# A change to a kernel

A Trainium2 kernel in Tile. Each change is traced through the code before it is run; then its result is given, and at the end why.

## The inputs

From the reference program:

~~~python
D_MODEL = 1024
BATCH = 1
SEQ = 256
DEPTH = 2
GRID_W = 64
CTX_LEN = 256
WIN_H = 8
WIN_W = 16
HD_A = 64
H_A = D_MODEL // 2 // HD_A
H_B = 4
DV_B = D_MODEL // 2 // H_B
DK_B = DV_B // 2
MLSTM_CHUNK = 64
HD_C = 128
H_C = D_MODEL // HD_C
KV_C = max(H_C // 4, 1)
Q_BLOCK = 128
ROPE_THETA = 10000.0
N_EXPERTS = 16
N_GROUPS = 4
EXP_PER_GROUP = N_EXPERTS // N_GROUPS
TOP_K = 2
D_FF_EXPERT = D_MODEL // 2
N_EVEN = (DEPTH + 1) // 2
N_ODD = DEPTH // 2
D_MIX = H_A * HD_A + H_B * DV_B
SIZES_EVEN = (H_A * HD_A, H_A * HD_A, H_A * HD_A,
              H_B * DK_B, H_B * DK_B, H_B * DV_B, H_B * DV_B, 4 * H_B)
D_IN_EVEN = sum(SIZES_EVEN)
SIZES_ODD = (H_C * HD_C, KV_C * HD_C, KV_C * HD_C)
D_IN_ODD = sum(SIZES_ODD)
EPS = 1e-6
NEG_BIG = -1e30
N_HEADS = 8
HEAD_DIM = 128
N_KV_HEADS = 2
ROPE_FRACTION_DIV = 4
ROPE_THETA_2 = 500000.0
IDX_HEADS = 8
IDX_DIM = 64
TOPK_MAX = 256
CONF_WIDTH = D_MODEL
CONF_KERNEL = 31
SC_WIDTH = D_MODEL
SC_KERNEL = 3
FFN_DIM = 2816
def setup_inputs(seed=0):
    out = dict(first_inputs(seed))
    for name, value in second_inputs(seed + 1).items():
        if name != "x":
            out[name + "_2"] = value
    return out
def setup_inputs(seed=0):
    import zlib
    import numpy as np
    out = dict(_drawn_inputs(seed))
    spreads = {}
    factors = {'na_q_norm_g': 8.0,
     'na_k_norm_g': 7.615,
     'na_rpb': 8.0,
     'gqa_q_norm_g': 5.25,
     'gqa_k_norm_g': 5.199,
     'q_norm_g_2': 5.98,
     'k_norm_g_2': 5.862,
     'conf_conv_b_2': 4.98,
     'conf_ln_b_2': 8.0,
     'ffn_conv_b_2': 4.958}
    for name, (base, spread) in spreads.items():
        noise = np.random.default_rng([zlib.crc32(name.encode()), seed]).standard_normal(out[name].shape)
        drawn = base * np.exp(spread * noise) if base else spread * noise
        out[name] = __import__('jax').numpy.asarray(drawn.astype(out[name].dtype))
    for name, factor in factors.items():
        out[name] = (out[name] * factor).astype(out[name].dtype)
    return out
~~~

## The kernel

This version passes the check below. Parts that the changes do not touch are left out, as marked.

~~~python
from contextlib import ExitStack
import numpy as np
import concourse.bass as bass
import concourse.tile as tile
from concourse import mybir
F32 = mybir.dt.float32
F32R = mybir.dt.float32r
BF = mybir.dt.bfloat16
I32 = mybir.dt.int32
AF = mybir.ActivationFunctionType
ALU = mybir.AluOpType
AX = mybir.AxisListType
PSUM = bass.MemoryType.PSUM
P = 128
D = 1024
KD = D // P
# ... lines 17 to 19 left out
class Core:
    def __init__(self, tc, ctx, ins):
        self.tc, self.nc, self.ins = tc, tc.nc, ins
        nc = self.nc
        pool = lambda name, bufs, **kw: ctx.enter_context(tc.tile_pool(name=name, bufs=bufs, **kw))
        self.held = []
        self.splits = []
        self.between = None
# ... lines 28 to 39 left out
        self.ident = c.tile([P, P], F32, name="ident")
# ... lines 41 to 46 left out
        for L in range(2):
# ... lines 48 to 52 left out
    def acc(self, name="acc"):
        return self.acc_p.tile([P, 512], F32, name=name, tag="acc")
    def ps(self, name="ps"):
        return self.ps_p.tile([P, 512], F32, name=name, tag="ps")
    def raw(self, more=None):
        self.turn = (self.turn + 1) % (self.RAW + (self.MORE if more else 0))
        if self.turn < self.RAW:
            return self.raw_p.tile([P, 2, 512], F32, name="raw", tag="raw")
        return more.tile([P, 2, 512], F32, name="rawm", tag="rawm", bufs=self.MORE)
    def load(self, src, n):
        raw = self.raw()
        self.nc.sync.dma_start(raw[:, :, :n], src.rearrange("(k p) n -> p k n", p=P))
        return raw
    def split_w(self, raw, n=512):
        nc = self.nc
        h = self.wh_p.tile([P, 2, 512], F32R, name="wh", tag="wh")
# ... lines 69 to 87 left out
    def lin_tok(self, x, w, n, tiles, outs, raws=None):
# ... lines 89 to 94 left out
    def lin_feat(self, x, w, n, T, out, t0=0, raws=None):
        nk = w.shape[0] // P
        for k0, h, l in self.chunks(w, n, raws):
            for j in range(n // P):
                o, first = out(j)
# ... lines 100 to 120 left out
    def split(self, h, l, src, scale=None):
        nc = self.nc
        if scale is None:
            nc.scalar.copy(h, src)
            nc.vector.tensor_tensor(l, src, h, op=ALU.subtract)
        else:
            nc.scalar.activation(h, src, AF.Copy, scale=scale)
            return nc.vector.scalar_tensor_tensor(l, src, scale, h, op0=ALU.mult, op1=ALU.subtract)
    def transpose(self, out, in_):
        n = in_.partition_size() if hasattr(in_, "partition_size") else in_.shape[0]
        self.nc.tensor.transpose(out, in_, self.ident[:n, :n])
    def rsqrt_small(self, out, ms, n):
        self.nc.gpsimd.tensor_tensor(out, ms, self.mhalf[:, :n], op=ALU.pow)
class Stats:
# ... lines 135 to 140 left out
    def gather(self, x, i=0, place=None):
# ... lines 142 to 144 left out
        last = nc.scalar.activation(sq.rearrange("p (n w) -> p n w", w=256), x, AF.Square)
# ... lines 146 to 151 left out
    def settle(self):
# ... lines 153 to 155 left out
        for i, sq in self.sq.items():
            half = sq[:, :256]
            if sq.shape[1] > 256:
                last = nc.vector.tensor_tensor(half, half, sq[:, 256:], op=ALU.add)
# ... lines 160 to 200 left out
NF = FF // P
# ... lines 202 to 204 left out
    at, n = {}, 0
    for name, w in (("n1", 8), ("cw", 8 * TAPS), ("cb", 8), ("lg", 8), ("lb", 8), ("sw", 24), ("n2", 8), ("qk", 2),
                    ("fw", 3 * 2 * NF), ("fb", 2 * NF)):
        at[name] = (n, w)
# ... lines 209 to 219 left out
def block2_layer(c, L, x, xs, w, st, out=None):
    nc, tc = c.nc, c.tc
    T = 256
    at, ncol = cols2()
# ... lines 224 to 240 left out
                t = s.tile([P, T], F32, name="nt", tag="nt", bufs=3)
# ... lines 242 to 247 left out
        c.between = lambda: next(steps, None)
    def finish(steps):
        c.between = None
        for _ in steps:
            pass
    with ExitStack() as ctx:
# ... lines 254 to 267 left out
        def conv_in(j):
            first = j == 0
# ... lines 270 to 349 left out
        ps = c.ps()
# ... lines 351 to 471 left out
        oh, ol = c.pair2()
        for k in range(0, 8, 2):
            c.split(oh[:, k:k + 2, :], ol[:, k:k + 2, :], qT[:, k:k + 2, :])
        gt = gates(1)
        branch(gt, (oh, ol), w["w_attn_out"], False)
        for k in range(0, 8, 4):
            y = conf[:, k:k + 4, :]
            for tap in range(TAPS):
# ... lines 480 to 483 left out
                for i in range(4):
                    wv = g("cw", (k + i) * TAPS + tap)
                    if tap == 0:
                        nc.scalar.activation(y[:, i, :], src[:, i, :], AF.Identity, bias=g("cb", k + i), scale=wv)
# ... lines 488 to 495 left out
        def norm_steps():
# ... lines 497 to 504 left out
            nc.scalar.activation(mu, tot[:, :T], AF.Copy, scale=1.0 / D)
            yield
            lst = Stats(c)
            for k in range(0, KD, 2):
                nc.vector.tensor_tensor(conf[:, k:k + 2, :], conf[:, k:k + 2, :],
                                        mu.unsqueeze(1).to_broadcast((P, 2, T)), op=ALU.subtract)
# ... lines 511 to 514 left out
            for k in range(KD):
                t_ = s.tile([P, T], F32, name="nt", tag="nt", bufs=3)
                nc.vector.scalar_tensor_tensor(t_, conf[:, k, :], g("lg", k), r, op0=ALU.mult, op1=ALU.mult)
                z = conf[:, k, :]
                nc.scalar.activation(z, t_, AF.Silu, bias=g("lb", k))
                c.split(ch[:, k, :], cl[:, k, :], z)
# ... lines 521 to 529 left out
        for k in range(0, KD, 2):
            c.split(mh[:, k:k + 2, :], ml[:, k:k + 2, :], mg[:, k:k + 2, :], scale=0.5)
# ... lines 532 to 539 left out
    with ExitStack() as ctx:
        s = ctx.enter_context(c.tmp_pool(name=f"f2_{L}"))
        h, rb, steps = normed("n2", st, "rb")
        rb2 = rb.unsqueeze(1).to_broadcast((P, 2, T))
        fh = s.tile([P, NF, T], F32R, name="fh")
        fl = s.tile([P, NF, T], F32R, name="fl")
        def conv(ps, dst, f0, first):
            u = s.tile([P, 2, T + 2], F32, name="u", tag="u", bufs=2)
            nc.gpsimd.memset(u[:, :, :2], 0.0)
            if first:
# ... lines 550 to 553 left out
            for i in range(2):
                f = f0 + i
                nc.scalar.activation(dst[:, i, :], ps[:, i, :], AF.Identity, bias=g("fb", f), scale=g("fw", 3 * f + 2))
# ... lines 557 to 559 left out
        for j0 in range(0, NF, 4):
# ... lines 561 to 563 left out
            first = j0 == 0
            if first:
                stepwise(steps)
            ba = c.lin_feat2(xs if first else h, w["w_up"][:, c0:c0 + n], n)
            for b in range(n // 256):
                t_ = s.tile([P, 2, T], F32, name="ga", tag="ga", bufs=4)
                conv(ba[b], t_, j0 + 2 * b, first)
                gs.append(t_)
            ba = c.lin_feat2(xs if first else h, w["w_up"][:, FF + c0:FF + c0 + n], n)
            if first:
                finish(steps)
            for b in range(n // 256):
                va = s.tile([P, 2, T], F32, name="va", tag="va", bufs=2)
                conv(ba[b], va, NF + j0 + 2 * b, first)
                th = s.tile([P, 2, T], F32, name="fth", tag="fth", bufs=2)
                nc.scalar.activation(th, gs[b], AF.Silu)
                nc.vector.tensor_tensor(th, th, va, op=ALU.mult)
                k = j0 + 2 * b
                c.split(fh[:, k:k + 2, :], fl[:, k:k + 2, :], th)
        if out is not None:
            xt = to_token_major(c, s, x)
            for j in range(2):
                cols = slice(j * 512, j * 512 + 512)
                ba = [c.acc(), c.acc()]
                c.lin_tok((fh, fl), w["w_down"][:, cols], 512, (0, 1), ba)
# ... lines 589 to 593 left out
        for j in range(2):
            ba = c.lin_feat2((fh, fl), w["w_down"][:, j * 512:(j + 1) * 512], 512)
            for b in range(2):
                k = 4 * j + 2 * b
                nc.vector.tensor_tensor(x[:, k:k + 2, :], x[:, k:k + 2, :], ba[b], op=ALU.add)
                scaled(c, xs, x, c.n1[:, L + 1, :], (k, k + 1))
                (st.gather_later if j else st.gather)(x[:, k:k + 2, :])
    return xs, st
def block2_consts(c, pool):
    nc = c.nc
    c.const2 = pool
    part = lambda n: pool.tile([P, KD, 256], F32R, name=n, tag=n)
    c.pair2 = lambda: (part("bh"), part("bl"))
    bh = part("bh")
# ... lines 608 to 611 left out
    return bh, part("bl")
# ... lines 613 to 622 left out
def to_token_major(c, pool, x):
    nc = c.nc
    out = []
    for t in range(2):
        xt = pool.tile([P, D], F32, name=f"xt{t}")
# ... lines 628 to 632 left out
        out.append(xt)
# ... lines 634 to 636 left out
def silu_cols(c):
# ... lines 638 to 642 left out
    th = c.b1.tile([P, KD, 2], F32, name="cth")
    nc.scalar.activation(th, cv, AF.Tanh, scale=0.5)
    nc.vector.tensor_scalar(th, th, 0.5, 0.5, op0=ALU.mult, op1=ALU.add)
    nc.vector.tensor_tensor(cs[:, :, :2], th, cv, op=ALU.mult)
    c.cs = cs
class Mods:
    def __init__(self, c, L):
        self.c, self.L = c, L
        self.m = c.b1.tile([P, 48, 2], F32, name=f"mod{L}")
        self.b = c.b1.tile([P, 48], F32, name=f"adab{L}")
        c.nc.sync.dma_start(self.b, c.ins[f"adab_{L}"])
    def part(self, sc, bank, slots=()):
        c, nc = self.c, self.c.nc
        w = c.ins["ada_w"][self.L]
        o = bank()
        for k in range(KD):
# ... lines 659 to 662 left out
            for g in range(4):
                nc.tensor.matmul(o[32 * g:32 * g + 32, :], c.cs[:, k, :], raw[g // 2][:, g % 2, :], start=k == 0,
                                 stop=k == KD - 1, skip_group_check=True)
# ... lines 666 to 674 left out
        bias = self.b[:, 16 * sc:16 * sc + 16].rearrange("p (g j) -> p g j", g=4)
        for r in range(2):
            nc.vector.tensor_tensor(dst[:, :, :, r], src[:, :, :, r], bias, op=ALU.add)
# ... lines 678 to 680 left out
    def scale(self, name, i, gain):
        nc = self.c.nc
        a = self.c.b1.tile([P, KD, 2], F32, name=f"{name}{self.L}")
# ... lines 684 to 687 left out
def modulate(c, s, segs, A, mods, shift, put, ring=None):
    for k in range(KD):
        for i, (x, r, rstd) in enumerate(segs):
            if ring is None:
                t = s.tile([P, 256], F32, name="nt", tag="nt", bufs=3)
            else:
                t = ring[:, (k * len(segs) + i) % ring.shape[1], :]
            ins = c.nc.vector.scalar_tensor_tensor(t, x[:, k, :], A[:, k, r:r + 1], rstd, op0=ALU.mult, op1=ALU.mult)
            put(i, k, t, mods.col(shift, k, r))
    return ins.ins
def modulate_split(c, s, segs, A, mods, h):
    nc = c.nc
    def put(i, k, t, b):
        hv, lv = (v[:, k, 256 * i:256 * i + 256] for v in h)
        nc.scalar.activation(hv, t, AF.Identity, bias=b)
        nc.vector.scalar_tensor_tensor(lv, t, b, hv, op0=ALU.add, op1=ALU.subtract)
    modulate(c, s, segs, A, mods, 0, put)
def modulate_normed(c, s, segs, A, mods, h):
    nc = c.nc
    for k, (xn, r, t0) in ((k, seg) for k in range(KD) for seg in segs):
        hv, lv = (v[:, k, t0:t0 + 256] for v in h)
        a, b = A[:, k, r:r + 1], mods.col(0, k, r)
        nc.scalar.activation(hv, xn[:, k, :], AF.Identity, bias=b, scale=a)
        t = s.tile([P, 256], F32, name="nt", tag="nt", bufs=2)
        nc.vector.tensor_scalar(t, xn[:, k, :], a, b, op0=ALU.mult, op1=ALU.add)
        nc.vector.tensor_tensor(lv, t, hv, op=ALU.subtract)
def softmax_rows(c, s, pr, ps, n, scale=None):
# ... lines 715 to 720 left out
    nc.scalar.activation(pr[:, :n], ps[:, :n], AF.Exp, bias=mx, scale=1.0 if scale is None else scale, accum_out=sm)
    nc.vector.reciprocal(sm, sm)
    nc.vector.tensor_scalar(pr[:, :n], pr[:, :n], sm, None, op0=ALU.mult)
def even_mixer(c, s, h, nMr, gq, xl, xc, mods, ada):
    nc, ins = c.nc, c.ins
    W = ins["even_w_in"]
    c.between = lambda: ada(1)
# ... lines 728 to 738 left out
    banks = [c.acc() for _ in range(4)]
# ... lines 740 to 745 left out
    c.split(wgh, wgl, wg)
    o = c.acc()
# ... lines 748 to 750 left out
    nc.scalar.activation(G, o, AF.Identity, bias=cst[:, 2:3])
    ps = c.ps()
# ... lines 753 to 758 left out
    for o, c0 in ((pi, 0), (pf, 64)):
        for p in range(4):
            nc.tensor.matmul(o[0:32, p * P:(p + 1) * P], Gt[:, p, c0:c0 + 32], c.ident, start=True, stop=True,
                             skip_group_check=True)
            nc.tensor.matmul(o[32:64, p * P:(p + 1) * P], Gt[:, order[p], c0 + 32:c0 + 64], rev, start=True,
                             stop=True, skip_group_check=True)
# ... lines 765 to 770 left out
    nc.scalar.activation(e1, e1, AF.Ln, bias=c.ones[:R, 0:1])
# ... lines 772 to 784 left out
    for p in range(4):
        xq = t2((P, 3, R))
        ps = c.ps()
        for i in range(3):
            nc.tensor.transpose(ps[:, i * R:(i + 1) * R], q3[i][:, p * P:(p + 1) * P], c.ident[:R, :R])
# ... lines 790 to 793 left out
    ps = c.ps()
# ... lines 795 to 799 left out
    banks = [c.acc() for _ in range(4)]
# ... lines 801 to 812 left out
    for dst, c0, gain in ((qaT, 0, gqs), (kaT, 512, cst[:, 1:2])):
        banks = [c.acc() for _ in range(4)]
# ... lines 815 to 818 left out
        for t in range(4):
# ... lines 820 to 827 left out
            nc.vector.tensor_tensor(qn, qn, m.unsqueeze(2).to_broadcast((P, 8, 64)), op=ALU.mult)
            qns.append(qn)
        late = dst, qns, gain
    va = s.tile([P, 4, 512], F32, name="va", tag="va")
    banks = [c.acc() for _ in range(4)]
# ... lines 833 to 838 left out
    for hd in range(4):
        ada(2)
        r0 = 64 * (hd % 2)
        if hd % 2 == 0:
            qs, ks = (s.tile([P, 2, 512], F32R, name=n, tag="t4", bufs=3) for n in ("mqs", "mks"))
            for v, j in ((qs, hd // 2), (ks, 2 + hd // 2)):
                c.split(v[:, 0, :], v[:, 1, :], mqk[:, j, :])
        qT, kT = qs[r0:r0 + 64], ks[r0:r0 + 64]
        nb = []
        for d in range(2):
            b = c.ps()
            nc.tensor.matmul(b, c.ident[:8, 4 * d + hd:4 * d + hd + 1].to_broadcast((8, P)), nMr, start=True, stop=True)
            nb.append(b)
        PT = {}
        for jt in range(4):
            i0 = 0 if jt < 2 else 256
            S = c.acc()
            c.mm3(S[:, i0:], [kT[:, a, jt * P:(jt + 1) * P] for a in (0, 1)], [qT[:, a, i0:] for a in (0, 1)], True, True)
            for d in range(2):
# ... lines 858 to 862 left out
                bias = gq[:, jt, 0, 4 * d + hd:4 * d + hd + 1]
                dg = slice(jt * P, (jt + 1) * P)
                nc.vector.tensor_tensor(E[:, dg], nb[d][:, dg], tri[:, d, :], op=ALU.add)
                nc.scalar.activation(E[:, dg], E[:, dg], AF.Exp, bias=bias)
                for a, b in rest:
                    nc.scalar.activation(E[:, a:b], nb[d][:, a:b], AF.Exp, bias=bias)
# ... lines 869 to 873 left out
        for it in range(4):
            num = c.acc()
            for d in range(2):
                js = need[d][it]
                for j in js:
                    p0 = it * P - (0 if j < 2 else 256)
                    nc.tensor.matmul(num[:, 129 * d:129 * d + 129], PT[d, j][:, p0:p0 + P], mv[:, j, hd, :],
# ... lines 881 to 883 left out
            nc.vector.scalar_tensor_tensor(dn, nv[:, :, 128], -1.0, gq[:, it, 2, hd:hd + 5:4], op0=ALU.mult,
# ... lines 885 to 887 left out
            hv = hm[:, it, hd, :]
# ... lines 889 to 891 left out
    banks = [c.acc() for _ in range(4)]
# ... lines 893 to 898 left out
    for t in range(4):
# ... lines 900 to 906 left out
        for hd in range(4):
            nc.vector.scalar_tensor_tensor(y[:, hd, :], hm[:, t, hd, :], m[:, hd:hd + 1], mg_g[:, hd * P:(hd + 1) * P],
# ... lines 909 to 911 left out
        ps = c.ps()
        for j in range(4):
            c.transpose(ps[:, j * P:(j + 1) * P], y[:, j, :])
        c.split(cat[0][:, 4:8, t * P:(t + 1) * P], cat[1][:, 4:8, t * P:(t + 1) * P],
                ps.rearrange("p (j q) -> p j q", q=P), scale=0.5)
    for hp in range(4):
        ada(1)
        qk = s.tile([P, 4, 512], F32R, name="naqk", tag=("mv", "hm")[hp % 2])
        for i, v in enumerate((qaT, kaT)):
            c.split(qk[:, 2 * i, :], qk[:, 2 * i + 1, :], v[:, hp, :])
        for seg in (1, 0):
            nk = 4 if seg else 2
            po = c.ps()
            for i in range(2):
                hd = 2 * hp + i
                r0 = 64 * i
                if seg:
                    bias = t2((P, 2, 256), "nab")
                    nc.sync.dma_start(bias, ins["e_rpb"][hd])
                pT = t4((P, 4, 2, P), "pT")
                for tq in range(2):
                    q0 = 256 * seg + tq * P
                    ps = c.acc()
                    c.mm3(ps[:, :nk * P], [qk[r0:r0 + 64, a, q0:q0 + P] for a in (0, 1)],
                          [qk[r0:r0 + 64, a, :nk * P] for a in (2, 3)], True, True)
                    if seg:
                        nc.vector.tensor_tensor(ps[:, 256:], ps[:, 256:], bias[:, tq, :], op=ALU.add)
# ... lines 939 to 944 left out
                for b in range(nk):
                    nc.tensor.matmul(po[r0:r0 + 64, :256], va[:, b, hd * 64:hd * 64 + 64],
                                     pT[:, b].rearrange("p t q -> p (t q)"), start=b == 0, stop=b == nk - 1,
                                     skip_group_check=True)
            t0 = 256 * seg
            c.split(cat[0][:, hp, t0:t0 + 256], cat[1][:, hp, t0:t0 + 256], po[:, :256])
    c.between = None
    ada(upto=24)
    st = Stats(c)
    for j in range(2):
        banks = [c.acc() for _ in range(4)]
        c.lin_feat(cat, ins["even_w_out"][:, j * 512:(j + 1) * 512], 512, 512, lambda i: (banks[i], True))
        for i in range(4):
            k = 4 * j + i
            for x, r, t0 in ((xc, 1, 0), (xl, 0, 256)):
                nc.vector.scalar_tensor_tensor(x[:, k, :], banks[i][:, t0:t0 + 256], mods.col(2, k, r), x[:, k, :],
# ... lines 961 to 963 left out
NE, FE = 16, 512
LATE = 2
AHEAD = 5
def rest_of_experts(c, s, L, segs, mods, hd, oh, wk, pk, overi, nt):
    nc, tc, ins = c.nc, c.tc, c.ins
    T = nt * P
    w1, w3, w2 = (ins[n][L] for n in ("exp_w1", "exp_w3", "exp_w2"))
    rest_d = c.dram.tile([NE, T], F32, name=f"rest{L}")
    flag = nc.values_load(overi[0:1, 0:1], min_val=0, max_val=1)
    with tc.If(flag > 0):
        rest = s.tile([P, nt, NE], F32, name="rest", tag="beats")
        part = s.tile([P, nt, NE], F32, name="restp", tag="rank")
        w = s.tile([P, 2, nt], F32, name="restw")
        nc.vector.tensor_scalar(w, pk, float(P), None, op0=ALU.is_ge)
        nc.vector.tensor_tensor(w, wk, w, op=ALU.mult)
        for k in range(2):
            nc.vector.tensor_tensor(part if k else rest, oh[:, k], w[:, k].unsqueeze(2).to_broadcast((P, nt, NE)),
                                    op=ALU.mult)
        nc.vector.tensor_tensor(rest, rest, part, op=ALU.add)
# ... lines 983 to 989 stand in the diff
            wc = s.tile([P, nt], F32, name="restc")
            nc.sync.dma_start(wc, rest_d[bass.ds(e, 1), :].rearrange("o (t p) -> p (o t)", p=P))
            for t in range(nt):
                row = s.tile([P, D], F32, name="resth", tag="xt", bufs=2)
                nc.sync.dma_start(row, hd[t * P:(t + 1) * P, :])
                hT = s.tile([P, KD, P], F32, name="resthT", tag="xt", bufs=2)
                for j in range(2):
                    ps = c.ps()
                    for i in range(4):
                        c.transpose(ps[:, i * P:(i + 1) * P], row[:, (4 * j + i) * P:(4 * j + i + 1) * P])
                    nc.vector.tensor_copy(hT[:, 4 * j:4 * j + 4, :], ps.rearrange("p (i q) -> p i q", q=P))
# ... lines 1001 to 1007 stand in the diff
                nc.scalar.activation(f, a, AF.Tanh, scale=0.5)
                nc.vector.scalar_tensor_tensor(f, f, 1.0, a, op0=ALU.add, op1=ALU.mult)
                nc.vector.scalar_tensor_tensor(f, f, 0.5, b, op0=ALU.mult, op1=ALU.mult)
                ps = c.ps()
                for i in range(4):
                    c.transpose(ps[:, i * P:(i + 1) * P], f[:, i * P:(i + 1) * P])
                fT = s.tile([P, 4, P], F32, name="restt", tag="xt", bufs=2)
                nc.vector.tensor_copy(fT, ps.rearrange("p (i q) -> p i q", q=P))
                x, r = segs[t // 2]
                t0 = (t % 2) * P
# ... lines 1018 to 1024 stand in the diff
                    y = s.tile([P, FE], F32, name="resty", tag="xt", bufs=2)
                    nc.scalar.activation(y, o, AF.Copy, scale=wc[:, t:t + 1])
                    ps = c.ps()
                    for i in range(4):
                        c.transpose(ps[:, i * P:(i + 1) * P], y[:, i * P:(i + 1) * P])
                    for i in range(4):
                        k = 4 * j + i
                        nc.vector.scalar_tensor_tensor(x[:, k, t0:t0 + P], ps[:, i * P:(i + 1) * P], mods.col(5, k, r),
                                                       x[:, k, t0:t0 + P], op0=ALU.mult, op1=ALU.add)
def zeros(c, L, T, zero):
    nc = c.nc
    yd = c.dram.tile([2 * T, D], F32, name=f"yd{L}")
    nc.gpsimd.memset(zero, 0.0)
    for i in range(2 * T // P):
        nc.sync.dma_start(yd[i * P:(i + 1) * P, :].rearrange("p (a n) -> p a n", a=2),
                          zero.unsqueeze(1).to_broadcast((P, 2, 512)))
    return yd
def moe(c, s, L, segs, mods, A, st, yd, later):
    nc, tc, ins = c.nc, c.tc, c.ins
    T = 256 * len(segs)
    nt = T // P
    w1, w3, w2 = (ins[n][L] for n in ("exp_w1", "exp_w3", "exp_w2"))
    c.MORE = 20 if later else 19
    rw = s.tile([P, KD, 32], F32, name="rw")
    nc.sync.dma_start(rw, ins["m_rw"])
    mc = s.tile([P, 2 * NE + 12 + 2 * P], F32, name="mc")
    nc.sync.dma_start(mc, ins["m_cst"])
    rb = mc[:, 0:NE]
    tokp = mc[:, NE:NE + 12].rearrange("p (a t) -> p a t", a=3)
    slot = mc[:, NE + 12:NE + 12 + P]
    pick = mc[:, NE + 12 + 2 * P:]
    cr = c.ps()
    for k in range(KD):
# ... lines 1058 to 1069 stand in the diff
    rstds = st.rstd(0, len(segs))
    made = []
# ... lines 1072 to 1084 stand in the diff
    nc.vector.tensor_copy(ub, mc[:, NE + 12 + P:NE + 12 + 2 * P])
    ob = s.tile([P, P], BF, name="ob")
    nc.gpsimd.memset(ob, 1.0)
    small = lambda n, *w, dt=F32: s.tile([P, *w, nt, NE], dt, name=n)
    beats = s.tile([P, nt * 4, 16], F32, name="beats")
    nc.gpsimd.memset(beats, 0.0)
    sc, sl = small("sc"), small("sl")
    known = nc.scalar.activation(sc, lg[:, :nt * NE].rearrange("p (t e) -> p t e", e=NE), AF.Tanh, scale=0.5).ins
    hd = c.dram.tile([T, D], F32, name=f"hd{L}")
    xts = []
    for t in range(nt):
# ... lines 1096 to 1106 stand in the diff
    tt = nc.vector.tensor_tensor
    nc.vector.tensor_scalar(sc, sc, 0.5, 0.5, op0=ALU.mult, op1=ALU.add)
    tt(sl, sc, rb.unsqueeze(1).to_broadcast((P, nt, NE)), op=ALU.add)
    pr = sl.rearrange("p t (g a b) -> p (t g) a b", a=2, b=2)
    hi = s.tile([P, nt * 4, 2], F32, name="hi")
    tt(hi, pr[:, :, :, 0], pr[:, :, :, 1], op=ALU.max)
# ... lines 1113 to 1127 left out
    tt(fg, fg, fh2.rearrange("p t h -> p (t h)").unsqueeze(2).to_broadcast((P, nt * 2, 2)), op=ALU.mult)
# ... lines 1129 to 1131 left out
    for e, f, op in ((2, 0, ALU.is_ge), (0, 2, ALU.is_gt)):
        tt(ab[:, :, e:e + 2, f:f + 2], v[:, :, f:f + 2].unsqueeze(2).to_broadcast(shp),
           v[:, :, e:e + 2].unsqueeze(3).to_broadcast(shp), op=op)
# ... lines 1135 to 1139 left out
    oh = small("oh", 2)
    g16 = lambda a: a.rearrange("p t (g e) -> p (t g) e", g=4)
    fgb = fg.rearrange("p h b -> p (h b)").unsqueeze(2).to_broadcast((P, nt * 4, 4))
    nc.vector.scalar_tensor_tensor(g16(both), rank, 1.5, fgb, op0=ALU.is_lt, op1=ALU.mult)
    for k in range(2):
        nc.vector.scalar_tensor_tensor(g16(oh[:, k]), rank, float(k), fgb, op0=ALU.is_equal, op1=ALU.mult)
    pp = c.ps()
    for t in range(nt + 1):
        for j in range(min(t + 1, nt)):
            nc.tensor.matmul(pp[:, t * NE:(t + 1) * NE], ub if j == t else ob, both[:, j, :], start=j == 0,
                             stop=j == min(t, nt - 1), skip_group_check=True)
    q0 = s.tile([P, nt], F32, name="q0")
    nc.vector.scalar_tensor_tensor(q0, pp[:, 0:nt * NE:NE], 1.0, both[:, :, 0], op0=ALU.add, op1=ALU.mult)
# ... lines 1153 to 1176 stand in the diff
    nc.vector.tensor_tensor(rk[:, :, :, 1, :], oh, tokp[:, 1:3, :nt].unsqueeze(3).to_broadcast(shp), op=ALU.mult)
    tp = small("tp", 2)
    nc.vector.tensor_tensor(tp, oh, pp[:, :nt * NE].rearrange("p (t e) -> p t e", e=NE).unsqueeze(1).to_broadcast(shp),
                            op=ALU.mult)
    pk = s.tile([P, 2, nt], F32, name="pk")
    nc.vector.tensor_reduce(pk, tp, axis=AX.X, op=ALU.add)
    po = c.ps()
    sbs = [s.tile([P, nt, P], F32R, name="slotb", tag=t) for t in ("fh", "fl")]
    sb = []
    for n, (k, t) in enumerate((k, t) for k in range(2) for t in range(nt)):
        b = sbs[k][:, t, :]
        nc.vector.tensor_scalar(b, slot, pk[:, k, t:t + 1], None, op0=ALU.is_equal)
        nc.tensor.matmul(po[:, :2 * NE], b, rk[:, k, t].rearrange("p a e -> p (a e)"), start=n == 0,
                         stop=n == 2 * nt - 1, skip_group_check=True)
        sb.append((b, k, t))
# ... lines 1192 to 1200 left out
    overi = s.tile([1, 1], I32, name="overi")
    nc.vector.tensor_copy(overi, over[0:1, 1:2])
    ws = small("ws", 2)
    nc.vector.tensor_tensor(ws, oh, sc.unsqueeze(1).to_broadcast(shp), op=ALU.mult)
    wk = s.tile([P, 2, nt], F32, name="wk")
    nc.vector.tensor_reduce(wk, ws, axis=AX.X, op=ALU.add)
    den = s.tile([P, nt], F32, name="den")
    nc.vector.tensor_tensor(den, wk[:, 0], wk[:, 1], op=ALU.add)
    nc.vector.reciprocal(den, den)
    nc.vector.tensor_tensor(wk, wk, den.unsqueeze(1).to_broadcast((P, 2, nt)), op=ALU.mult)
    nc.vector.tensor_tensor(ws, oh, wk.unsqueeze(3).to_broadcast(shp), op=ALU.mult)
    wsr = small("wsr", 2, 2, dt=F32R)
# ... lines 1213 to 1219 stand in the diff
        c.lastload = nc.sync.dma_start(v, w.rearrange("(p k a) n -> k p a n", k=4, p=P)[k]).ins
        return raw
    parts = lambda w: [lambda k=k: part(w, k) for k in range(4)]
    queue = []
    for e in range(NE + 1):
        if e < NE:
# ... lines 1226 to 1228 left out
    c.turn = c.RAW - 1
    ready = []
    for i in range(c.RAW + c.MORE):
        with tc.issue_after(c.lastload) if i >= c.MORE else ExitStack():
            ready.append(queue.pop(0)())
    def take():
# ... lines 1235 to 1241 stand in the diff
                                     bounds_check=T - 1, oob_is_err=False)
    def tokens(e):
        xg = xgs[e % 3]
        for j in range(2):
            ps = c.ps()
            for i in range(4):
                c.transpose(ps[:, i * P:(i + 1) * P], xg[:, (4 * j + i) * P:(4 * j + i + 1) * P])
            split_tokens(j, ps)
        if e + 2 < NE:
            gather(e + 2)
        return xh, xl
    def up(e, x, last):
        a, b = c.acc(), c.acc()
        c.lin_tok(x, w1[e], 512, (0,), (a,), raws=take)
        if last is not None:
            last = features(last)
        c.lin_tok(x, w3[e], 512, (0,), (b,), raws=take)
        nc.scalar.activation(th, a, AF.Tanh, scale=0.5)
        nc.vector.scalar_tensor_tensor(th, th, 1.0, a, op0=ALU.add, op1=ALU.mult)
        f = s.tile([P, FE], F32, name="mtf", tag="mtf")
        q = lambda a: a.rearrange("t (p i) -> t p i", i=4)
        nc.vector.tensor_tensor(f.rearrange("t (i p) -> t p i", i=4), q(th), q(b), op=ALU.mult)
        return f, last
    def features(f):
        ps = c.ps()
        for i in range(4):
            c.transpose(ps[:, i * P:(i + 1) * P], f[:, i * P:(i + 1) * P])
        c.split(fh, fl, ps.rearrange("p (i q) -> p i q", q=P), scale=0.5)
        return fh, fl
    done = [None, None]
    def down(e, fh, fl):
        o = [c.acc(), c.acc()]
        for k in range(4):
            wh, wl = c.split_w(take())
            for j in range(2):
                done[0] = c.mm3(o[j], (fh[:, k, :], fl[:, k, :]), (wh[:, j, :], wl[:, j, :]), k == 0, k == 3)
        w = wsl[:, e:e + 1]
        if e < NE - LATE:
            y = s.tile([P, D], F32, name="ye", tag="xt", bufs=2)
            for j in range(2):
                nc.scalar.activation(y[:, j * 512:(j + 1) * 512], o[j], AF.Copy, scale=w)
            scatter(e, y)
        else:
            yh, yl = (s.tile([P, D], F32R, name=n, tag="rawm", bufs=c.MORE) for n in ("yh", "yl"))
            for j in range(2):
                done[1] = c.split(yh[:, j * 512:(j + 1) * 512], yl[:, j * 512:(j + 1) * 512], o[j], scale=w)
            return yh, yl
# ... lines 1289 to 1296 stand in the diff
        for t in range(nt):
            g = []
            for k in range(2):
                g.append(c.raw().rearrange("p a b -> p (a b)"))
                nc.sync.dma_start(g[k], rows[t, :, k])
            gs.append(g)
    x, f = (xh, xl), None
    ys = []
# ... lines 1305 to 1310 stand in the diff
                    nc.tensor.matmul(pw[:, :NE], b, wsr[:, a, k, t], start=a == n == 0, stop=a == 1 and n == 2 * nt - 1,
                                     skip_group_check=True)
            wsl = s.tile([P, NE], F32, name="wsl")
            nc.vector.tensor_copy(wsl, pw[:, :NE])
        if e + 1 < NE:
            x = tokens(e + 1)
        if e > 0:
            ys.append(down(e - 1, *last))
        if e == NE - LATE:
            rows_back()
            which = s.tile([P, LATE, T], F32R, name="which", tag="rawm", bufs=c.MORE)
            for i in range(LATE):
                for t in range(nt):
                    nc.vector.tensor_scalar(which[:, i, t * P:(t + 1) * P], slot, float(P * t), lastt[:, i:i + 1],
                                            op0=ALU.add, op1=ALU.is_equal)
    f = features(f)
    ys.append(down(NE - 1, *f))
    ys = ys[NE - LATE:]
    for g in gs:
        with tc.issue_after(done[1].ins if g is gs[-1] else c.splits[-1]):
            nc.vector.tensor_tensor(g[0], g[0], g[1], op=ALU.add)
    def first_sum(k, ts):
        for t in ts:
            nc.tensor.matmul(banks[k][:, t * P:(t + 1) * P], gs[t][0][:, k * P:(k + 1) * P], c.ident, start=t == 0,
                             stop=False, skip_group_check=True)
    st = Stats(c)
    banks = []
    with tc.issue_after(done[0].ins):
        banks += [(c.ps if k < 3 else c.acc)() for k in range(AHEAD)]
# ... lines 1340 to 1342 left out
        for k in range(KD):
            if k >= AHEAD:
                banks.append(c.acc())
                first_sum(k, range(nt))
            ps = banks[k]
            for i, yy in enumerate(ys):
                for a, y in enumerate(yy):
                    nc.tensor.matmul(ps[:, :T], y[:, k * P:(k + 1) * P], which[:, i, :], start=False,
                                     stop=i == LATE - 1 and a == 1, skip_group_check=True)
            for i, (x, r) in enumerate(segs):
                nc.vector.scalar_tensor_tensor(x[:, k, :], ps[:, 256 * i:256 * i + 256], mods.col(5, k, r), x[:, k, :],
                                               op0=ALU.mult, op1=ALU.add)
            if k % 2:
                for i, (x, r) in enumerate(segs):
# ... lines 1357 to 1361 left out
    if not later:
        c.held = [(st.settle().ins, q.ins)] * 3
    return st
def odd_mixer(c, s, xl, xc, st, mods, A, ada):
    nc, ins = c.nc, c.ins
# ... lines 1367 to 1378 left out
    h.append(s.tile([P, KD, 512], F32R, name="hl"))
    rstds = st.rstd(0, 2)
    modulate_split(c, s, ((xc, 1, rstds[0]), (xl, 0, rstds[1])), A, mods, h)
# ... lines 1382 to 1385 left out
    for a in range(2):
        bc = lambda v: v.unsqueeze(1).to_broadcast((P, 2, v.shape[-1]))
# ... lines 1388 to 1391 left out
    def heads(pv, n, a, t, dst, m=None):
# ... lines 1393 to 1412 left out
        bc = lambda v: v.unsqueeze(1).to_broadcast((P, n, v.shape[-1]))
# ... lines 1414 to 1418 left out
    c.between = lambda: ada(1)
    banks = [c.acc() for _ in range(4)]
# ... lines 1421 to 1437 left out
    for j in range(2):
        banks = [c.acc() for _ in range(2)]
# ... lines 1440 to 1447 left out
    c.between = None
    for hd in range(8):
        ada(2)
        if hd == 1:
            queries(1)
        g0 = hd // 4
        pT = pTs[hd % 3]
        for tq in range(2):
            ps = c.acc()
            nc.tensor.matmul(ps, qT[:, hd, tq * P:(tq + 1) * P], kT[:, g0, :], start=True, stop=True)
            pr = t2((P, 512))
            softmax_rows(c, s, pr, ps, 512, qm[:, tq, hd:hd + 1])
# ... lines 1460 to 1467 left out
        c.split(cat[0][:, hd, :], cat[1][:, hd, :], po[:, :256])
    ada(upto=40)
    st = Stats(c)
    for j in range(2):
        banks = c.lin_feat2(cat, ins["odd_w_out"][:, j * 512:(j + 1) * 512], 512)
        for i in range(4):
            k = 4 * j + i
            nc.vector.scalar_tensor_tensor(xl[:, k, :], banks[i // 2][:, i % 2, :], mods.col(2, k, 0), xl[:, k, :],
                                           op0=ALU.mult, op1=ALU.add)
            st.add(0, xl[:, k:k + 1, :])
# ... lines 1478 to 1497 left out
def layout2(inp, L):
    v = lambda n: np.asarray(inp[n + "_2"])[L]
# ... lines 1500 to 1507 left out
def layout1(inp):
# ... lines 1509 to 1511 left out
    for L in range(2):
        out[f"adab_{L}"] = chan(v("ada_b")[L])
        out[f"gains_{L}"] = np.concatenate([chan(v("norm_mix_g")[L]), chan(v("norm_ffn_g")[L])], axis=1)
    w = v("even_w_in")[0]
    place = {0: 0, 1: 64, 2: 32, 3: 96}
    wg = np.zeros((D, P), np.float32)
# ... lines 1518 to 1560 left out
def program(tc, ins, out):
    nc = tc.nc
    with ExitStack() as ctx:
        c = Core(tc, ctx, ins)
        xl = c.act.tile([P, KD, 256], F32, name="xl")
        with ExitStack() as b1:
            c.b1 = b1.enter_context(c.tmp_pool(name="b1"))
            xc = c.b1.tile([P, KD, 256], F32, name="xc")
            with c.tmp_pool(name="even") as s:
# ... lines 1570 to 1573 left out
                for n, tag in (("ctx", "hm"), ("x", "va")):
                    xt.append(s.tile([P, 2, D], F32, name="xt", tag=tag))
# ... lines 1576 to 1578 left out
                for L in range(2):
                    g = c.b1.tile([P, 16], F32, name=f"gains{L}")
                    nc.sync.dma_start(g, ins[f"gains_{L}"])
                    gains.append(g)
                mods = [Mods(c, 0), Mods(c, 1)]
                st = Stats(c)
                for i, x in enumerate((xc, xl)):
# ... lines 1586 to 1590 left out
                first = mods[0].part(0, c.acc, slots)
                for _ in range(4):
                    next(first)
                xn = []
                for i, x in enumerate((xc, xl)):
                    r = st.rstd(2 * i)[0]
                    xn.append(s.tile([P, KD, 256], F32, name=f"xn{i}", tag=("mqk", "mv")[i]))
                    for k in range(KD):
                        nc.vector.tensor_tensor(xn[i][:, k, :], x[:, k, :], r, op=ALU.mult)
                for _ in first:
                    pass
                A = mods[0].scale("A", 1, gains[0][:, 0:8])
                modulate_normed(c, s, ((xn[0], 1, 0), (xn[1], 0, 256)), A, mods[0], h)
                bank = lambda: c.st_p.tile([P, 512], F32, name="ada", tag="st")
                later = (None for m, i in ((0, 1), (0, 2), (1, 0), (1, 1), (1, 2)) for _ in mods[m].part(i, bank))
# ... lines 1606 to 1611 left out
                st, yd = even_mixer(c, s, h, nMr, gq, xl, xc, mods[0], ada)
            A = mods[0].scale("B", 4, gains[0][:, 8:16])
            with c.tmp_pool(name="moe0") as s:
                st = moe(c, s, 0, [(xc, 1), (xl, 0)], mods[0], A, st, yd, False)
            A = mods[1].scale("A", 1, gains[1][:, 0:8])
            with c.tmp_pool(name="odd") as s:
                st, yd = odd_mixer(c, s, xl, xc, st, mods[1], A, ada)
            A = mods[1].scale("B", 4, gains[1][:, 8:16])
            with c.tmp_pool(name="moe1") as s:
                st = moe(c, s, 1, [(xl, 0)], mods[1], A, st, yd, True)
        xs = block2_consts(c, ctx.enter_context(c.tmp_pool(name="const2")))
        c.held = scaled(c, xs, xl, c.n1[:, 0, :], range(KD))[5:0:-2]
        for L in range(2):
            w = {n: ins[n][L] for n in W2}
            w["cols"], w["qkg"] = ins[f"cols_{L}"], ins[f"qkg_{L}"]
            xs, st = block2_layer(c, L, xl, xs, w, st, out if L == 1 else None)
def host_arrays(inputs):
# ... lines 1629 to 1637 left out
    for L in range(2):
        for n, a in layout2(inputs, L).items():
            arrays[f"{n}_{L}"] = a
    return {n: np.ascontiguousarray(a) for n, a in arrays.items()}
def kernel(**inputs):
# ... lines 1643 to 1646 left out
    ins = {n: nc.dram_tensor(f"in_{n}", a.shape, mybir.dt.from_np(a.dtype), kind="ExternalInput").ap()
           for n, a in arrays.items()}
    out = nc.dram_tensor("out", (256, D), F32, kind="ExternalOutput").ap()
# ... lines 1650 to 1652 left out
    return np.asarray(r.results[0]["out"]).reshape(1, 256, D)
~~~

## The check

Each version is built for the chip and then run in the instruction-level simulator with its race detector on. The run must end, and the outputs must be finite and agree with the reference within bounds. A version can fail by a data race, a semaphore race, a deadlock, NaN or inf, wrong values, a read of memory that it has not written, or a refusal by the build. The simulator fills memory that was never written with NaN and refuses most reads of bytes that still belong to an earlier tile. Tile gives a tile its slot at its first write; tiles of one tag take their slots in the order in which the code first writes them, while other ready work may be reordered; a deadlock over slots is found when the kernel is built.

## Change 1, to the kernel above

~~~diff
--- before.py
+++ after.py
@@ -983,7 +983,7 @@
         ps = c.ps()
         for t in range(nt):
             c.transpose(ps[:NE, t * P:(t + 1) * P], rest[:, t, :])
-        rr = s.tile([NE, T], F32, name="restr", tag="mtf")
+        rr = s.tile([NE, T], F32, name="restr", tag="mth")
         nc.vector.tensor_copy(rr, ps[:NE, :T])
         nc.sync.dma_start(rest_d[:, :], rr)
         with tc.For_i(0, NE, 1) as e:
@@ -1001,7 +1001,7 @@
                 a, b = c.acc(), c.acc()
                 for o, w in ((a, w1), (b, w3)):
                     for k in range(KD):
-                        wt = s.tile([P, FE], F32, name="restm", tag="mtf")
+                        wt = s.tile([P, FE], F32, name="restm", tag="mth")
                         nc.sync.dma_start(wt, w[bass.ds(e, 1), :, :].rearrange("o (p k) n -> k p (o n)", k=KD)[k])
                         nc.tensor.matmul(o, hT[:, k, :], wt, start=k == 0, stop=k == KD - 1)
                 f = s.tile([P, FE], F32, name="restf", tag="xt", bufs=2)
@@ -1018,7 +1018,7 @@
                 for j in range(2):
                     o = c.acc()
                     for k in range(4):
-                        wt = s.tile([P, FE], F32, name="restm", tag="mtf")
+                        wt = s.tile([P, FE], F32, name="restm", tag="mth")
                         nc.sync.dma_start(wt, w2[bass.ds(e, 1), k * P:(k + 1) * P, j * 512:(j + 1) * 512]
                                           .rearrange("o p n -> p (o n)"))
                         nc.tensor.matmul(o, fT[:, k, :], wt, start=k == 0, stop=k == 3)
@@ -1058,12 +1058,6 @@
         nc.tensor.matmul(cr[:NE, 0:2], rw[:, k, :NE], mods.m[:, 24 + k, :], start=k == 0, stop=k == KD - 1)
     crs = s.tile([NE, 2], F32, name="crs")
     nc.vector.tensor_copy(crs, cr[:NE, 0:2])
-    lg = c.acc()
-    lgt = lambda t: lg[:, t * NE:(t + 1) * NE]
-    for t in range(nt):
-        r = segs[t // 2][1]
-        nc.tensor.matmul(lgt(t), crs[:, r:r + 1].to_broadcast((NE, P)), c.ident[:NE, :NE], start=t == 0, stop=False,
-                         skip_group_check=True)
     hh = [s.tile([P, 2, T], F32, name="hT", tag=t) for t in ("xg0", "xg1", "xg2", "xh")]
     hT = lambda k, cols: hh[k // 2][:, k % 2, cols]
     ring = s.tile([P, 4 if nt > 2 else 3, 256], F32, name="nt", tag="nt")
@@ -1072,13 +1066,18 @@
     part = [c.acc() for _ in segs]
     def put(i, k, u, b):
         g = 32 * (k % 4)
-        made.append(nc.tensor.matmul(part[i][g:g + 32, :256], rw[:, k, :], u, start=k < 4, stop=k >= 4,
-                                     skip_group_check=True).ins)
-        nc.scalar.activation(hT(k, slice(256 * i, 256 * i + 256)), u, AF.Identity, bias=b)
+        nc.tensor.matmul(part[i][g:g + 32, :256], rw[:, k, :], u, start=k < 4, stop=k >= 4, skip_group_check=True)
+        made.append(nc.scalar.activation(hT(k, slice(256 * i, 256 * i + 256)), u, AF.Identity, bias=b).ins)
     last = modulate(c, s, [(x, r, rstds[i]) for i, (x, r) in enumerate(segs)], A, mods, 3, put, ring)
     sg = s.tile([P, T], F32, name="sg", tag="mtf")
     for i in range(len(segs)):
         nc.vector.tensor_copy(sg[:, 256 * i:256 * i + 256], part[i][:, :256])
+    lg = c.acc()
+    lgt = lambda t: lg[:, t * NE:(t + 1) * NE]
+    for t in range(nt):
+        r = segs[t // 2][1]
+        nc.tensor.matmul(lgt(t), crs[:, r:r + 1].to_broadcast((NE, P)), c.ident[:NE, :NE], start=t == 0, stop=False,
+                         skip_group_check=True)
     for t in range(nt):
         nc.tensor.matmul(lgt(t), sg[:, t * P:(t + 1) * P], pick, start=False, stop=True, skip_group_check=True)
     ub = s.tile([P, P], BF, name="ub")
@@ -1096,11 +1095,10 @@
         xt = s.tile([P, D], F32, name="xt", tag=("xt", "xt", "nt", "xg0")[t], **({"bufs": 2} if t < 2 else {}))
         xv = xt.rearrange("t (j p) -> t p j", j=KD)
         for j in range(2):
+            ps = c.ps() if (2 * t + j) % 2 else c.acc()
+            for i in range(4):
+                c.transpose(ps[:, i * P:(i + 1) * P], hT(4 * j + i, slice(t * P, (t + 1) * P)))
             with tc.issue_after(made[-1]):
-                ps = c.ps()
-                for i in range(4):
-                    c.transpose(ps[:, i * P:(i + 1) * P], hT(4 * j + i, slice(t * P, (t + 1) * P)))
-            with tc.issue_after(known):
                 nc.scalar.copy(xv[:, 64 * j:64 * j + 64, :], ps.rearrange("t (p j) -> t p j", j=KD))
         nc.gpsimd.dma_start(hd[t * P:(t + 1) * P, :], xt)
         xts.append(xt)
@@ -1153,24 +1151,23 @@
     hot = s.tile([P, nt, P], F32, name="hot", tag="mtf")
     for t in range(nt):
         placed = nc.vector.tensor_scalar(hot[:, t, :], slot, 1.0, q0[:, t:t + 1], op0=ALU.add, op1=ALU.is_equal).ins
-    c.held = [(placed,)] * 2 + [(last, made[-1])]
-    first = []
-    for j in range(2):
+    c.held = [(placed,)] * 2 + [(last, known)]
+    xh, xl = (s.tile([P, KD, P], F32R, name=n, tag=n) for n in ("xh", "xl"))
+    def split_tokens(j, ps):
+        c.split(xh[:, 4 * j:4 * j + 4, :], xl[:, 4 * j:4 * j + 4, :], ps.rearrange("p (i q) -> p i q", q=P))
+    def first_tokens(j):
         ps = c.ps()
         for i in range(4):
             for t in range(nt):
                 nc.tensor.matmul(ps[:, i * P:(i + 1) * P], xts[t][:, (4 * j + i) * P:(4 * j + i + 1) * P], hot[:, t, :],
                                  start=t == 0, stop=t == nt - 1, skip_group_check=True)
-        first.append(ps)
-    xh, xl = (s.tile([P, KD, P], F32R, name=n, tag=n) for n in ("xh", "xl"))
-    def split_tokens(j, ps):
-        c.split(xh[:, 4 * j:4 * j + 4, :], xl[:, 4 * j:4 * j + 4, :], ps.rearrange("p (i q) -> p i q", q=P))
-    for j in range(2):
-        split_tokens(j, first[j])
+        split_tokens(j, ps)
+    first_tokens(0)
     xgs = [None] * 3
-    for i in (1, 2, 0):
-        xgs[i] = s.tile([P, D], F32, name=f"xg{i}", tag=f"xg{i}")
-        nc.gpsimd.memset(xgs[i], 0.0)
+    def places(*which):
+        for i in which:
+            xgs[i] = s.tile([P, D], F32, name=f"xg{i}", tag=f"xg{i}")
+            nc.gpsimd.memset(xgs[i], 0.0)
     shp = (P, 2, nt, NE)
     rk = s.tile([P, 2, nt, 2, NE], F32R, name="rk")
     nc.vector.tensor_tensor(rk[:, :, :, 0, :], oh, tokp[:, 0, :nt].unsqueeze(1).unsqueeze(3).to_broadcast(shp), op=ALU.mult)
@@ -1213,7 +1210,7 @@
     nc.scalar.copy(wsr[:, 0], ws)
     nc.vector.tensor_tensor(wsr[:, 1], ws, wsr[:, 0], op=ALU.subtract)
     fh, fl = (s.tile([P, 4, P], F32R, name=n, tag=n) for n in ("fh", "fl"))
-    th = s.tile([P, FE], F32, name="mth")
+    th = s.tile([P, FE], F32, name="mth", tag="mth")
     def part(w, k):
         raw = c.raw(s)
         v = raw if w.shape[-1] == 512 else raw.rearrange("p a n -> p (a n)").unsqueeze(1)
@@ -1235,7 +1232,6 @@
         if queue and len(ready) < c.RAW + c.MORE:
             ready.append(queue.pop(0)())
         return ready.pop(0)
-    rest_of_experts(c, s, L, segs, mods, hd, oh, wk, pk, overi, nt)
     def gather(e):
         nc.gpsimd.indirect_dma_start(out=xgs[e % 3], out_offset=None, in_=hd[:, :],
                                      in_offset=bass.IndirectOffsetOnAxis(ap=idx[:, e:e + 1], axis=0),
@@ -1289,8 +1285,14 @@
     def scatter(e, y):
         nc.gpsimd.indirect_dma_start(out=yd[:, :], out_offset=bass.IndirectOffsetOnAxis(
             ap=idx[:, NE + e:NE + e + 1], axis=0), in_=y, in_offset=None, bounds_check=2 * T - 1, oob_is_err=False)
+    places(1, 2)
     gather(1)
     gather(2)
+    c.between = lambda: between()
+    def between():
+        c.between = None
+        first_tokens(1)
+        places(0)
     rows = yd.rearrange("(t p k) d -> t p k d", p=P, k=2)
     gs = []
     def rows_back():
@@ -1305,6 +1307,7 @@
     for e in range(NE):
         f, last = up(e, x, f)
         if e == 0:
+            rest_of_experts(c, s, L, segs, mods, hd, oh, wk, pk, overi, nt)
             pw = c.ps()
             for a in range(2):
                 for n, (b, k, t) in enumerate(sb):
~~~

### Trace

1. The diff in order.
 - `restr` and both `restm` tiles move from tag "mtf" to tag "mth" in pool `s`.
 - `lg` (one acc bank) and its seed matmuls move from before the `part` banks to after the `sg` copies.
 - `made` now collects the ScalarE activations that write `hT`, not the matmuls.
 - The first transposes alternate between `c.acc()` and `c.ps()`, and the copy into `xv` is issued after `made[-1]`.
 - `c.held` ends with `(last, known)`.
 - `first_tokens(j)` replaces the list `first`. j = 0 runs at once, and j = 1 runs from `between`. `places` does the xg memsets, 1 and 2 before the gathers and 0 from `between`.
 - `th` gets the explicit tag "mth".
 - `rest_of_experts` moves from before `gather` to inside the loop at e == 0, after `up(0)`.

2. The lg move. Does anything read `lg` before its seed? The seed matmul has `start=t == 0`. The next group, `matmul(lgt(t), sg..., pick, start=False, stop=True)`, follows it in text, and MATMULs complete in program order on TensorE. With nt = 4, the t = 0 seed clears the bank's bits. Seeds t = 1..3 find them clear and overwrite their own 16 columns, then the `pick` matmuls add. This is what the Trainium skill's PSUM page requires. `crs` is copied from `cr` before the move and is still present. Closed by the order of those two loops.

3. The transposes. t = 0..3, j = 0..1 gives indices 0..7, so the even ones take acc and the odd ones take ps. Each bank is drained by `nc.scalar.copy(xv[...], ps...)`, so acc slots free one after another. `lg` is held only until `known`, which is traced before this loop. The `part` banks are drained by the `sg` copies, traced before `lg`. `hT` is written in `put` before the transposes read it. No circular wait. The copy has an added edge to `made[-1]`, which is an earlier ScalarE instruction. Closed.

4. `first_tokens(1)`. Who writes `xh[:, 4:8, :]` before `up(0)` reads it? `c.between` is set after `gather(2)`, and the place where `lin_tok` calls it lies in left-out lines (chunks, split_w). Which trip calls it cannot be read here. The other callers (`c.between = lambda: ada(1)`) show that it is called from the weight walk. One weight part holds two k rows of 512, so a call within the first two parts would come before k = 4. This stays open and nothing is built on it.

5. `xgs[0]` and its tag "xg0". The order of first writes on "xg0" is `hh[0]` (in `put`), `xts[3]` (nt = 4), then `xgs[0]` (in `places(0)`). `xts[3]` is last read by the matmuls of `first_tokens(1)`, traced just before `places(0)`. For T = 512 the hT reads end before that too. The first user of `xgs[0]` after the memset is `gather(3)`, issued from `tokens(1)` at e = 0 by `if e + 2 < NE: gather(e + 2)`, which is after `up(0)`. If `between` fired in `up(0)`, `xgs[0]` is a tile by then. `xgs[1]` and `xgs[2]` are made by `places(1, 2)` ahead of `gather(1)`. Closed on that condition.

6. Tag "xt" (bufs=2). First writes run `xts[0]`, `xts[1]`, then inside the If `row`, `hT`, `f`, `fT`, `y`, then `ye` in `down`. `xts[0]` and `xts[1]` are last read in `first_tokens(1)`, again before the If. Closed by the same condition.

7. Tags "fh", "fl", "beats" and "rank". The `sbs` tiles on "fh"/"fl" are read by `matmul(pw..., b, wsr...)` at e = 0. The later `fh`/`fl` are first written in `features(last)` of `up(1)`, after that read. `rest` takes "beats" and `restp` takes "rank" after the ranking has been consumed into `oh`. `oh`, `wk` and `pk` are only read after they are made in the printed lines. Closed.

8. Tag "mtf". f of expert 0 is `s.tile([P, FE], F32, name="mtf", tag="mtf")`, written at the end of `up(0)` and read in `features(last)` of `up(1)`. It lives across the new place of `rest_of_experts`, so leaving `restr` on "mtf" would have collided. The diff moves those tiles to "mth". Is "mth" free at that place?

9. Tag "mth". `th = s.tile([P, FE], F32, name="mth", tag="mth")` is executed once, before the loop. `up` makes no new tile and writes the closure's one:
 `nc.scalar.activation(th, a, AF.Tanh, scale=0.5)`.
 - e = 0: `up(0)` gives `th` its first write, so `th` takes the slot.
 - Still e = 0: `rest_of_experts` first writes `restr` by `nc.vector.tensor_copy(rr, ps[:NE, :T])`, tag "mth". It needs a slot.
 - e = 1: `up(1)` writes and reads the same `th`. A middle trip e = 8 does likewise, and so does e = 15.
 A tile's release depends on all of its accessors, so `th` gives up its slot only after the `tensor_tensor` reading `q(th)` in `up(15)`.

10. How many slots does "mth" have? `th`, `restr` and `restm` pass no `bufs`, so the pool default applies. `tmp_pool` is in left-out lines, but tiles from its pools ask for more than one slot explicitly (`tag="xt", bufs=2`, `tag="va", bufs=2`), which points to a default of one. `mc`, `rw` and the three separately tagged `xg0`..`xg2` read the same way. With one slot, `restr` waits for `up(15)`.

11. Can `up(1)`..`up(15)` run ahead of `restr`, so that the wait ends? `up(1)` begins with `a, b = c.acc(), c.acc()`. Inside the If, `rest_of_experts` also takes `a, b = c.acc(), c.acc()` and `o = c.acc()` under the same tag "acc". Tiles of one tag are first written in code order, so the acc tiles of `up(1)` come after those of the If. The If block is scheduled as one discrete unit, so its acc tiles cannot be written while its `restr` has no slot. The `pw = c.ps()` after the call has the same position on tag "ps", behind the `c.ps()` tiles of the If. Hence `restr` waits for `th`'s release, that release waits for `up(1)`, and `up(1)` waits for the If that holds `restr`. The cycle is closed.

12. Does the runtime flag rescue it? With `flag` at 0 the body would be skipped on the chip, but slots are assigned when the schedule is built, and the block is built whatever the flag is. Before the change the call stood ahead of the loop and used "mtf": its tiles were released before f of `up(0)` was first written, and `th` was first written after it. Neither condition holds now for "mth".

13. Space. [P, FE] F32 is 2048 bytes per partition. [NE, T] with T = 512 is 2048 bytes too. Tag "mth" does not grow, so no refusal for room arises from it.

14. Weighing. The lg move, the transposes and the tags "xt", "xg0" and "fh"/"fl" give no fault in the printed lines. The place where `between` fires is unseen. The slot cycle on "mth" does not depend on timing: one long-lived `th` brackets short-lived tiles of its own single-slot tag, and the acc order ties the later `up` calls behind them. It would be met at build time, before any value is computed. The only doubt is a pool default above one. The forecast is a deadlock over slots.

Verdict before the run: it deadlocks (chance of passing: 5 in 100).

### Result

The version deadlocked.

~~~text
DeadlockException: Deadlock detected!
Tile wh_4441 (needed by I-4443, InstTensorCopy from kernel.py::74) is waiting for a slot of tag 'wh' (without tag= or offset=, a tile's tag is its name) of pool 'wh' (bufs=3); all of that tag's slots are held by wh_4405, wh_4417, wh_4429.
Tile restr_3852 (needed by I-3838, BassTileConditionalBlock from kernel.py::973) is waiting for a slot of tag 'mth' of pool 'moe0' (bufs=1); all of that tag's slots are held by mth_3637.
Tile rawm_4458 (needed by I-4459, InstDMACopy from kernel.py::1217) is waiting for a slot of tag 'rawm' (without tag= or offset=, a tile's tag is its name) of pool 'moe0' (bufs=19); all of that tag's slots are held by rawm_3660, rawm_3662, rawm_3664, rawm_3666, rawm_3668, rawm_3670, rawm_3672, rawm_3674, rawm_3735, rawm_3747, rawm_3759, rawm_3771, rawm_3783, rawm_3795, rawm_3807, rawm_4403, rawm_4415, rawm_4427, rawm_4439.
Tile raw_4585 (needed by I-4586, InstDMACopy from kernel.py::1217) is waiting for a slot of tag 'raw' (without tag= or offset=, a tile's tag is its name) of pool 'raw' (bufs=8); all of that tag's slots are held by raw_3676, raw_3678, raw_3680, raw_3682, raw_3684, raw_3686, raw_3688, raw_3690.
If the tiles on a line above must be live at the same time, raise bufs= for their tag or give some of them another tag.
  line 1653, in kernel: with tile.TileContext(nc) as tc:
~~~

## Trying a fix

Steps 9 to 11 found this fault. mth_3637 is the single th written by every up(e) and holds the one slot (bufs=1) of 'mth' in 'moe0', so restr_3852, needed by the conditional block I-3838, waits; the 'wh', 'rawm' and 'raw' lines are the expert work queued behind it.

~~~diff
--- before.py
+++ after.py
@@ -1211,5 +1211,4 @@
     nc.vector.tensor_tensor(wsr[:, 1], ws, wsr[:, 0], op=ALU.subtract)
     fh, fl = (s.tile([P, 4, P], F32R, name=n, tag=n) for n in ("fh", "fl"))
-    th = s.tile([P, FE], F32, name="mth", tag="mth")
     def part(w, k):
         raw = c.raw(s)
@@ -1253,4 +1252,5 @@
             last = features(last)
         c.lin_tok(x, w3[e], 512, (0,), (b,), raws=take)
+        th = s.tile([P, FE], F32, name="mth", tag="mth")
         nc.scalar.activation(th, a, AF.Tanh, scale=0.5)
         nc.vector.scalar_tensor_tensor(th, th, 1.0, a, op0=ALU.add, op1=ALU.mult)
~~~

Each up(e) now owns its th, last read by the multiplication into f. The slot therefore passes from up(0) to restr, then restm, then up(1), in code order, while f of expert 0 stays on "mtf". The tag keeps one slot of 2048 bytes, so space is unchanged. The remaining risks are a second wait inside the If, likely on "xt", and the unseen place where between fires. Chance of passing: 88 in 100.

The patched version passed the check.

The run confirms that one `th` per `up(e)` lets the build finish and the values pass; the patched version was not run on a chip. The patch cures the fault and gives up no printed part of the change. Calling the 'wh', 'rawm' and 'raw' lines work "queued behind it" is likely rather than shown. A tag of their own for `restr` and `restm` would take another 2048 bytes per partition if it has one slot; it was not run.

## Why change 1 failed

The deciding rule is that a tile keeps its slot until its last access, and another tile of a one-slot tag waits for that release. It comes from Tile's release rule. Before the change `restr` and `restm` used "mtf", and the call stood before `up(0)`, hence before any write to `th` or to the `f` of an expert.

On a chip. The build stops while the instructions are being ordered, so no program exists and nothing reaches a chip.

The trace in hindsight. Steps 9 to 11 decided it. Step 10 inferred a pool default of one from explicit `bufs=2` calls, as `tmp_pool` is left out, and the message settled it with `bufs=1`. Step 11's dependence through the acc and ps order fits the message but is not named in it. Steps 4, 5 and 6 rest on where `between` fires, in left-out lines. The deadlock settles nothing there, though the patched version, which keeps that code, met no fault from it. Step 12's account of the flag is borne out: the waiting instruction is the `BassTileConditionalBlock` itself, met while building.

To carry over. When a block of code moves into a loop, or its temporaries get another tag, list every tile of that tag whose accesses lie on both sides of the new place. With bufs=1, a tile made once before the loop and reused in each trip leaves no slot, until the last trip is done with it, for a short-lived one first written after it. That wait is a deadlock when a later trip must itself wait for the block that uses the short-lived tile.
